# A change to a kernel

A Trainium2 kernel in raw Bass. Each change is traced through the code before it is run; then its result is given, and at the end why.

## The inputs

From the reference program:

~~~python
D_MODEL = 1024
BATCH = 1
SEQ = 512
DEPTH = 2
D_MIX = D_MODEL
D_RNN = D_MIX // 2
RNN_HEADS = 8
RNN_BLOCK = D_RNN // RNN_HEADS
CONV_WIDTH = 4
CONV_PAD = (2, 1)
LRU_C = 8.0
GLA_HEADS = 4
GLA_DV_TOTAL = D_MIX - D_RNN
GLA_DK_TOTAL = GLA_DV_TOTAL // 2
GLA_DV = GLA_DV_TOTAL // GLA_HEADS
GLA_DK = GLA_DK_TOTAL // GLA_HEADS
GLA_RANK = 16
GLA_TAU = 16.0
GLA_CHUNK = 64
D_FF = ((8 * D_MODEL + 2) // 3 + 255) // 256 * 256
D_IN = 2 * D_RNN + 2 * GLA_DK_TOTAL + 2 * GLA_DV_TOTAL + 2 * GLA_RANK
RMS_EPS = 1e-6
kernel_name = 'hymba_rglru_gla_encoder'
_drawn_inputs = setup_inputs
def setup_inputs(seed: int = 0) -> dict:
    key = jax.random.key(seed)
    ks = jax.random.split(key, 24)
    L = DEPTH
    def nrm(k, shape, scale):
        return jax.random.normal(k, shape, jnp.float32) * scale
    def gain(k, shape):
        return 1.0 + nrm(k, shape, 0.02)
    u = jax.random.uniform(ks[10], (L, 2, D_RNN), jnp.float32, minval=0.9, maxval=0.999)
    a = u ** (1.0 / LRU_C)
    lam = jnp.log(a) - jnp.log1p(-a)
    return {
        'x': nrm(ks[0], (BATCH, SEQ, D_MODEL), 1.0),
        'mix_norm_pre': gain(ks[1], (L, D_MODEL)),
        'mix_norm_post': gain(ks[2], (L, D_MODEL)),
        'w_in': nrm(ks[3], (L, D_MODEL, D_IN), D_MODEL ** -0.5),
        'conv_w': nrm(ks[4], (L, CONV_WIDTH, D_RNN), CONV_WIDTH ** -0.5),
        'conv_b': nrm(ks[5], (L, D_RNN), 0.01),
        'lru_w_a': nrm(ks[6], (L, 2, RNN_HEADS, RNN_BLOCK, RNN_BLOCK), RNN_BLOCK ** -0.5),
        'lru_b_a': nrm(ks[7], (L, 2, D_RNN), 0.01),
        'lru_w_x': nrm(ks[8], (L, 2, RNN_HEADS, RNN_BLOCK, RNN_BLOCK), RNN_BLOCK ** -0.5),
        'lru_b_x': nrm(ks[9], (L, 2, D_RNN), 0.01),
        'lru_lambda': lam,
        'rnn_out_norm': gain(ks[11], (L, D_RNN)),
        'gla_w_gate': nrm(ks[12], (L, 2, GLA_RANK, GLA_DK_TOTAL), GLA_RANK ** -0.5),
        'gla_b_gate': nrm(ks[13], (L, 2, GLA_DK_TOTAL), 0.1),
        'gla_out_norm': gain(ks[14], (L, GLA_DV)),
        'w_out': nrm(ks[15], (L, D_MIX, D_MODEL), D_MIX ** -0.5),
        'ffn_norm_pre': gain(ks[16], (L, D_MODEL)),
        'ffn_norm_post': gain(ks[17], (L, D_MODEL)),
        'w_ffn_gate': nrm(ks[18], (L, D_MODEL, D_FF), D_MODEL ** -0.5),
        'w_ffn_up': nrm(ks[19], (L, D_MODEL, D_FF), D_MODEL ** -0.5),
        'w_ffn_down': nrm(ks[20], (L, D_FF, D_MODEL), D_FF ** -0.5),
    }
def setup_inputs(seed=0):
    import zlib
    import numpy as np
    out = dict(_drawn_inputs(seed))
    spreads = {}
    factors = {'lru_b_a': 28.504,
     'lru_b_x': 8.0,
     'rnn_out_norm': 8.666,
     'gla_out_norm': 14.314,
     'ffn_norm_post': 3.333}
    for name, (base, spread) in spreads.items():
        noise = np.random.default_rng([zlib.crc32(name.encode()), seed]).standard_normal(out[name].shape)
        drawn = base * np.exp(spread * noise) if base else spread * noise
        out[name] = __import__('jax').numpy.asarray(drawn.astype(out[name].dtype))
    for name, factor in factors.items():
        out[name] = (out[name] * factor).astype(out[name].dtype)
    return out
~~~

## The kernel

This version passes the check below. Parts that the changes do not touch are left out, as marked.

~~~python
from contextlib import ExitStack
import concourse.bass as bass
from concourse import mybir
ALU = mybir.AluOpType
ACT = mybir.ActivationFunctionType
F32 = mybir.dt.float32
F32R = mybir.dt.float32r
U8 = mybir.dt.uint8
BF16 = mybir.dt.bfloat16
P = 128
EPS = 1e-6
LRU_C = 8.0
TAU = 16.0
CHUNK = 64
class Signal:
    def __init__(self, sem, per_layer, before=0):
        self.sem, self.per_layer, self.before = sem, per_layer, before
    def after(self, layer, n):
        return layer * self.per_layer + (n + self.before)
def trunk(nc, x, mix_norm_pre, mix_norm_post, w_in, conv_w, conv_b, lru_w_a, lru_b_a, lru_w_x,
          lru_b_x, lru_lambda, rnn_out_norm, gla_w_gate, gla_b_gate, gla_out_norm, w_out,
          ffn_norm_pre, ffn_norm_post, w_ffn_gate, w_ffn_up, w_ffn_down, out):
    LAYERS, D, D_IN = w_in.shape
    SEQ = x.shape[1]
    D_FF = w_ffn_gate.shape[2]
    D_RNN = conv_w.shape[2]
    RANK, DK_ALL = gla_w_gate.shape[2:]
    DV = gla_out_norm.shape[1]
    HEADS = (D - D_RNN) // DV
    DK = DK_ALL // HEADS
    assert (x.shape[0], SEQ, D, D_RNN, DK, DV, RANK) == (1, 512, 1024, 512, 64, 128, 16)
    NC = D // P
    NS = SEQ // P
    NR = D_RNN // P
    NF = D_FF // P
    PAIRS = HEADS // 2
    NDP = 2 * PAIRS
    NCH = SEQ // CHUNK
# ... lines 39 to 41 left out
    XR, LR, QK, V, G, GR = 0, NR, NR + 1, NR + 5, NR + 9, NR + 13
    IN_COLS = [c * P for c in range(NR)] + [D_IN - P] + [q0 + c * P for c in range(4)] \
        + [v0 + c * P for c in range(HEADS)] + [g0 + c * P for c in range(HEADS)] \
        + [D_RNN + c * P for c in range(NR)]
    B_OUT = len(IN_COLS)
    B_FF = B_OUT + NC
    B_DOWN = B_FF + 2 * NF
    DOWN_UNITS = [8, 8, NF - 16]
    NB = B_DOWN + 3 * NC
    RAW, SPL = 2, 4
    GAP = SPL - 1
    assert B_OUT % SPL == 1 and NC % SPL == 0 and (2 * NF) % SPL == 0 and (3 * NC) % SPL == 0
    def slot(b, ring):
        return (b if b < B_OUT else b + GAP) % ring
    def loads_before(b):
        return sum(slot(a, RAW) == slot(b, RAW) for a in range(b))
    LOADS = [sum(slot(a, RAW) == s for a in range(NB)) for s in range(RAW)]
    def free_after(b, ring):
        return b if b == B_OUT else b - ring + 1
# ... lines 61 to 67 left out
    COL_TANH = n_rows
    COL_EXP = n_rows + 2 * NR
    n_cols = n_rows + 4 * NR
    ctx = ExitStack()
    with ctx:
        def sb(name, shape, dt=F32, stack=ctx):
            return stack.enter_context(nc.sbuf_tensor(name, shape, dt))
        def sem(name):
            return ctx.enter_context(nc.semaphore(name))
        def signal(name, per_layer, before=0):
            return Signal(sem(name), per_layer, before)
        xT = sb("xT", [P, NC, SEQ])
# ... lines 80 to 84 left out
        sq = sb("sq", [P, 2, SEQ])
        y32 = sb("y32", [P, 2, SEQ])
# ... lines 87 to 92 left out
        ident = sb("ident", [P, P])
        ones = sb("ones", [P, P])
# ... lines 95 to 97 left out
        pre_gain = sb("pre_gain", [P, LAYERS + 1, NC])
        next_gain = sb("next_gain", [P, NC])
# ... lines 100 to 105 left out
        def at(first, n):
            return mix[:, first:first + n, :]
# ... lines 108 to 126 left out
        xs = at(0, 8).rearrange("p t s -> p (t s)").rearrange("p (t d) -> p t d", t=NS)
        mask32 = mix[:, 8, 0:2 * P].rearrange("p (d i) -> p d i", d=2)
        prow = mix[0:n_rows, 9, 0:LAYERS * P].rearrange("r (l p) -> r l p", l=LAYERS)
        sp = mix[:, 10, 0:8 * LAYERS * 2 * NR].rearrange("p (n l k) -> p n l k", n=8, l=LAYERS)
        bank = [ctx.enter_context(nc.psum_tensor(f"bank{i}", [P, SEQ], F32)) for i in range(8)]
        FIRST = [0, 1, 2, 3]
        PROJ = [0, 1]
        LRU_BANKS = [2, 3, 4, 5]
        T_BANKS = [6, 2, 3, 4]
        U_BANKS = [[2, 3], [4, 5]]
        S_BANKS = [[0, 1], [4, 5]]
        O_BANKS = [6, 2, 3, 0]
        OUT_BANKS = [4, 5]
        STAT = 7
        loaded = [Signal(sem(f"loaded{s}"), 16 * LOADS[s]) for s in range(RAW)]
        hi_made = signal("hi_made", NB)
        lo_made = signal("lo_made", NB, RAW)
        block_used = signal("block_used", NB, SPL)
        s_par, s_out = sem("s_par"), sem("s_out")
        s_x = [sem(f"s_x{n}") for n in range(NC // 2)]
        lru_loaded, gla_loaded = signal("lru_loaded", 4 * 16), signal("gla_loaded", 2 * 16)
        const_made, masks_made = sem("const_made"), sem("masks_made")
        par_turned, pcol_made, gain_made, sp_step, sp_exp = (
            sem(n) for n in ("par_turned", "pcol_made", "gain_made", "sp_step", "sp_exp"))
        x_turned, y_turned, y_rows = sem("x_turned"), sem("y_turned"), sem("y_rows")
        par_made, lru_zeroed, scores_zeroed = signal("par_made", 2), signal("lru_zeroed", 2), signal("scores_zeroed", 1)
        x_made = signal("x_made", 2 * NC, NC)
        SQ_RNN, SQ_HEAD, SQ_POST, SQ_POST1, N_SQ = 0, 4, 8, 16, 24
        sq_made = signal("sq_made", N_SQ)
        xsq_made, xacc_made = signal("xsq_made", 2 * NC, NC), signal("xacc_made", 2 * (NC - 1), NC - 1)
        ST_RNN, ST_HEAD, ST_POST, ST_PRE1, ST_POST1, N_ST = 1, 5, 9, 10, 11, 12
        stat_mm = signal("stat_mm", N_ST)
        stat_read, rstd_made = signal("stat_read", 9, 1), signal("rstd_made", 9)
        H_Y, H_X1, H_X2 = 0, NC, 2 * NC
        y32_made, y_hi, y_lo = signal("y32_made", NC), signal("y_hi", 3 * NC, NC), signal("y_lo", 3 * NC, NC)
        head_scaled = signal("head_scaled", HEADS)
        m_made, m_scaled, acc_made = signal("m_made", 16, 2), signal("m_scaled", 16), signal("acc_made", 16)
        gate_scaled, silu_made, up_scaled, g32_made = (
            signal(n, NF) for n in ("gate_scaled", "silu_made", "up_scaled", "g32_made"))
        ghi_made, glo_made = signal("ghi_made", NF), signal("glo_made", NF)
        conv_step, in_made = signal("conv_step", 4 * NR), signal("in_made", B_OUT)
        lru_mm, lru_sig, tanh_made = signal("lru_mm", 16), signal("lru_sig", 16), signal("tanh_made", 8)
        z_mm, z_abs, z_min, z_exp, z_log = (
            signal(n, NDP, 1) for n in ("z_mm", "z_abs", "z_min", "z_exp", "z_log"))
# ... lines 171 to 182 left out
        U_GROUPS = [range(0, 4), range(4, NCH - 1)]
        u_mm, state_made = signal("u_mm", NDP * 2), signal("state_made", NDP * (NCH - 1) * 2)
        score_mm, score_kept, o_mm = signal("score_mm", 8), signal("score_kept", 8), signal("o_mm", HEADS)
        def chunk_of(d, j):
            return j if d == 0 else NCH - 1 - j
        block = ctx.enter_context(nc.Block())
        @block.sync
        def _(sp_eng):
            def load_block(l, b, s, src, units=8):
                gap = free_after(b, RAW) if isinstance(b, int) else b + (1 - RAW)
                sp_eng.wait_ge(lo_made.sem, lo_made.after(l, gap))
                sp_eng.dma_start(raw[:, s, 0:units * P].rearrange("p (k c) -> p k c", k=units),
                                 src).then_inc(loaded[s].sem, 16)
            def cols(w, l, c):
                return w[l, :, bass.ds(c, P)].rearrange("(k p) c -> p k c", p=P)
            for n, s_part in enumerate(s_x):
                part = slice(n * 2 * P, (n + 1) * 2 * P)
                sp_eng.dma_start(xs[:, :, part], x[0, :, part].rearrange("(t p) d -> p t d", p=P)) \
                    .then_inc(s_part, 16)
            for name, src in (("mix_pre", mix_norm_pre), ("mix_post", mix_norm_post),
                              ("ffn_pre", ffn_norm_pre), ("ffn_post", ffn_norm_post),
                              ("conv_b", conv_b), ("rnn_norm", rnn_out_norm), ("gla_norm", gla_out_norm)):
                n = src.shape[1] // P
                sp_eng.dma_start(prow[rows[name]:rows[name] + n, :, :],
                                 src.rearrange("l (t p) -> t l p", p=P)).then_inc(s_par, 16)
            for name, src in (("conv_w", conv_w), ("b_a", lru_b_a), ("b_x", lru_b_x),
                              ("lam", lru_lambda), ("gla_b", gla_b_gate)):
                n = src.shape[1] * src.shape[2] // P
                sp_eng.dma_start(prow[rows[name]:rows[name] + n, :, :],
                                 src.rearrange("l w (t p) -> (w t) l p", p=P)).then_inc(s_par, 16)
            with sp_eng.Fori(0, LAYERS) as l:
                for b in range(RAW):
                    load_block(l, b, slot(b, RAW), cols(w_in, l, IN_COLS[b]))
                sp_eng.wait_ge(lru_zeroed.sem, lru_zeroed.after(l, 2))
                for g, w in enumerate((lru_w_a, lru_w_x)):
                    for odd in range(2):
                        src = w[l].rearrange("r (t q) i j -> q i (r t) j", q=2)[odd]
                        dst = lru_w.rearrange("p g r t j -> p g (r t) j")
                        sp_eng.dma_start(dst[64 * odd:64 * odd + 64, g, :, 64 * odd:64 * odd + 64],
                                         src).then_inc(lru_loaded.sem, 16)
                for d in range(2):
                    sp_eng.dma_start(mix[96 + RANK * d:96 + RANK * (d + 1), 33, d * DK_ALL:(d + 1) * DK_ALL],
                                     gla_w_gate[l, d]).then_inc(gla_loaded.sem, 16)
                for b in range(RAW, B_OUT):
                    load_block(l, b, slot(b, RAW), cols(w_in, l, IN_COLS[b]))
                for c in range(NC):
                    load_block(l, B_OUT + c, slot(B_OUT + c, RAW), cols(w_out, l, c * P))
                with sp_eng.Fori(0, NF // 2) as i:
                    for j in range(2):
                        load_block(l, i * 4 + (B_FF + 2 * j), 0, cols(w_ffn_gate, l, i * (2 * P) + j * P))
                        load_block(l, i * 4 + (B_FF + 2 * j + 1), 1, cols(w_ffn_up, l, i * (2 * P) + j * P))
                for c in range(NC):
                    k = 0
                    for j, units in enumerate(DOWN_UNITS):
                        b = B_DOWN + 3 * c + j
                        load_block(l, b, slot(b, RAW), w_ffn_down[l, k * P:(k + units) * P, bass.ds(c * P, P)]
                                   .rearrange("(k p) c -> p k c", p=P), units)
                        k += units
            for n in range(2 * NS):
                half, t = divmod(n, NS)
                sp_eng.wait_ge(y_rows, n + 1)
                sp_eng.dma_start(out[0, t * P:(t + 1) * P, half * 512:(half + 1) * 512],
                                 xs[:, t, half * 512:(half + 1) * 512]).then_inc(s_out, 16)
            sp_eng.wait_ge(s_out, 16 * 2 * NS)
        @block.gpsimd
        def _(pool):
            pool.memset(ones[:], 1.0).then_inc(const_made, 1)
            pool.memset(ident[:], 0.0).then_inc(const_made, 1)
            pool.memset(pre_gain[:, LAYERS, :], 0.0).then_inc(const_made, 1)
            pool.memset(reset[:], 1.0).then_inc(const_made, 1)
            pool.memset(mask32, 1.0).then_inc(const_made, 1)
            pool.wait_ge(const_made, 5)
            pool.affine_select(out=ident[:], in_=ident[:], compare_op=ALU.not_equal, fill=1.0, base=0,
                               pattern=[[-1, P]], channel_multiplier=1).then_inc(const_made, 1)
            pool.memset(reset[:].rearrange("p (n t) -> p n t", t=CHUNK)[:, :, 0:1], 0.0).then_inc(const_made, 1)
            for d in range(2):
                pool.affine_select(out=mask32[:, d, :], in_=mask32[:, d, :], compare_op=ALU.is_ge, fill=0.0, base=0,
                                   pattern=[[1 - 2 * d, P]], channel_multiplier=2 * d - 1).then_inc(const_made, 1)
            pool.wait_ge(const_made, 9)
            for d in range(2):
                pool.memset(mask32[64 * d:64 * d + 64, d, 64 * (1 - d):64 * (1 - d) + 64], 0.0).then_inc(const_made, 1)
            pool.wait_ge(const_made, 11)
            pool.memset(started[:], 0.0).then_inc(lo_made.sem, RAW)
            def rest(l, b, b_slot, s, units=8):
                pool.wait_ge(hi_made.sem, hi_made.after(l, b + 1))
                pool.wait_ge(block_used.sem, block_used.after(l, b_slot))
                pool.tensor_tensor(w_lo[:, s, 0:units * P], raw[:, s % RAW, 0:units * P],
                                   w_hi[:, s, 0:units * P].bitcast(F32), ALU.subtract).then_inc(lo_made.sem, 1)
            def rest_of(l, b, units=8):
                rest(l, b, free_after(b, SPL), slot(b, SPL), units)
            def sum_squares(l, n_sq, n_acc):
                for c in range(1, NC):
                    pool.wait_ge(xsq_made.sem, xsq_made.after(l, n_sq + c + 1))
                    if c > 1:
                        pool.wait_ge(xacc_made.sem, xacc_made.after(l, n_acc + c - 1))
                    pool.tensor_tensor(y32[:, 0, :], sq[:, 0, :] if c == 1 else y32[:, 0, :], sq[:, c % 2, :],
                                       ALU.add).then_inc(xacc_made.sem, 1)
            sum_squares(0, -NC, 1 - NC)
            with pool.Fori(0, LAYERS) as l:
                for b in range(B_OUT + NC + SPL):
                    rest_of(l, b)
                sum_squares(l, 0, 0)
                with pool.Fori(1, NF // 2) as i:
                    for j in range(4):
                        b = i * 4 + (B_FF + j)
                        rest(l, b, b + (1 - SPL), j)
                for b in range(B_DOWN, NB):
                    rest_of(l, b, DOWN_UNITS[(b - B_DOWN) % 3])
                sum_squares(l, NC, NC - 1)
        @block.scalar
        def _(act):
            def head(l, b, s, n_loads, gap, units=8):
                ring = loaded[s % RAW]
                act.wait_ge(ring.sem, ring.after(l, n_loads * 16 + 16))
                act.wait_ge(block_used.sem, block_used.after(l, gap))
                act.activation(w_hi[:, s, 0:units * P], raw[:, s % RAW, 0:units * P],
                               ACT.Copy).then_inc(hi_made.sem, 1)
            def head_of(l, b, units=8):
                head(l, b, slot(b, SPL), loads_before(b), free_after(b, SPL), units)
            def inverse_rms(l, n, mms, features, dst=rstd):
                act.wait_ge(stat_mm.sem, stat_mm.after(l, mms))
                act.activation(dst[:], bank[STAT][:], ACT.Ln, bias=EPS, scale=1.0 / features) \
                    .then_inc(stat_read.sem, 1)
                act.wait_ge(stat_read.sem, stat_read.after(l, n + 1))
                act.activation(dst[:], dst[:], ACT.Exp, scale=-0.5).then_inc(rstd_made.sem, 1)
            def split_and_square_x(l, n_x, n_acc, gain):
                for c in range(NC):
                    act.wait_ge(x_made.sem, x_made.after(l, n_x + c + 1))
                    act.activation(h_hi[:, c, :], xT[:, c, :], ACT.Copy, scale=gain(c)).then_inc(y_hi.sem, 1)
                    if c >= 2:
                        act.wait_ge(xacc_made.sem, xacc_made.after(l, n_acc + max(1, c - 2)))
                    act.activation(sq[:, c % 2, :], xT[:, c, :], ACT.Square).then_inc(xsq_made.sem, 1)
            def split_hi(l, c, n):
                act.wait_ge(y32_made.sem, y32_made.after(l, n + 1))
                act.activation(h_hi[:, c, :], y32[:, c % 2, :], ACT.Copy).then_inc(y_hi.sem, 1)
            def square_of_output(l, c, n_acc):
                act.wait_ge(m_made.sem, m_made.after(l, n_acc + c + 1))
                if c >= 2:
                    act.wait_ge(acc_made.sem, acc_made.after(l, n_acc + c - 1))
                act.activation(sq[:, c % 2, :], m[:, c, :], ACT.Square).then_inc(sq_made.sem, 1)
            act.wait_ge(const_made, 1)
            for n, signalled in enumerate((stat_read, z_abs, z_exp, z_log)):
                act.activation(begun[:, n:n + 1], ones[:, 0:1], ACT.Copy).then_inc(signalled.sem, 1)
            act.wait_ge(pcol_made, LAYERS)
            act.activation(sp[:, 0], pcol[:, :, rows["lam"]:rows["lam"] + 2 * NR], ACT.Abs).then_inc(sp_exp, 1)
            act.wait_ge(sp_exp, 1)
            act.activation(sp[:, 1], sp[:, 0], ACT.Exp, scale=-1.0).then_inc(sp_exp, 1)
            act.wait_ge(gain_made, 1)
            split_and_square_x(0, -NC, 1 - NC, lambda c: pre_gain[:, 0, c:c + 1])
            with act.Fori(0, LAYERS) as l:
                for b in range(SPL):
                    head_of(l, b)
                inverse_rms(l, 0, 1, D, rstd_h)
                for b in range(SPL, QK + 4 + SPL - 1):
                    head_of(l, b)
# ... lines 338 to 352 left out
                    act.wait_ge(z_min.sem, z_min.after(l, k + 1))
                    act.activation(qe[:, k, :], bank[T_BANKS[k]][:], ACT.Abs,
                                   bias=par[:, rows["gla_b"] + k:rows["gla_b"] + k + 1]).then_inc(z_abs.sem, 1)
                act.wait_ge(z_abs.sem, z_abs.after(l, NDP))
                act.activation(qe, qe, ACT.Exp, scale=-1.0).then_inc(z_exp.sem, NDP)
                head_of(l, V + 4)
                act.wait_ge(z_exp.sem, z_exp.after(l, NDP))
# ... lines 360 to 387 left out
                act.activation(gate_r, gate_r, ACT.Gelu_apprx_tanh).then_inc(gelu_made.sem, 1)
                head_of(l, B_OUT)
                head_of(l, B_OUT + 1)
                act.wait_ge(yrnn_made.sem, yrnn_made.after(l, 1))
                for c in range(NR):
                    if c >= 2:
                        act.wait_ge(stat_mm.sem, stat_mm.after(l, ST_RNN + c - 1))
                    act.activation(sq[:, c % 2, :], y_rnn[:, c, :], ACT.Square).then_inc(sq_made.sem, 1)
                inverse_rms(l, 1, ST_HEAD, D_RNN)
# ... lines 397 to 410 left out
                split_hi(l, NC - 1, NC - 1)
                for c in range(NC):
                    head_of(l, B_OUT + c + SPL)
                    square_of_output(l, c, 0)
                inverse_rms(l, 6, ST_POST + 1, D)
                split_and_square_x(l, 0, 0, lambda c: par[:, rows["ffn_pre"] + c:rows["ffn_pre"] + c + 1])
                inverse_rms(l, 7, ST_PRE1 + 1, D, rstd_h)
                with act.Fori(0, NF // 2) as i:
                    for j in range(2):
                        f = i * 2 + j
                        b = i * 4 + (B_FF + SPL + 2 * j)
# ... lines 422 to 429 left out
                for b in range(B_DOWN + SPL, NB):
                    head_of(l, b, DOWN_UNITS[(b - B_DOWN) % 3])
                    c, n = divmod(b - SPL - B_DOWN, 3)
                    if n == 2:
                        square_of_output(l, c, NC)
                square_of_output(l, NC - 2, NC)
                square_of_output(l, NC - 1, NC)
                inverse_rms(l, 8, N_ST, D)
                split_and_square_x(l, NC, NC - 1, lambda c: next_gain[:, c:c + 1])
        @block.tensor
        def _(pe):
            def passes(psum, s, unit, a_hi, a_lo, first, last):
                hi, lo = (w[:, s, unit * P:(unit + 1) * P] for w in (w_hi, w_lo))
                pe.matmul(psum, hi, a_hi, start=first, stop=False)
                pe.matmul(psum, hi, a_lo, start=False, stop=False)
                return pe.matmul(psum, lo, a_hi, start=False, stop=last)
            def project(l, b, s, psum, n_h=None):
                pe.wait_ge(lo_made.sem, lo_made.after(l, b + 1))
                if n_h is not None:
                    pe.wait_ge(y_lo.sem, y_lo.after(l, n_h))
                for k in range(NC):
                    last = passes(bank[psum][:], s, k, h_hi[:, k, :], h_lo[:, k, :], k == 0, k == NC - 1)
                last.then_inc(block_used.sem, 1)
            def project_first(l, b, n_h, n_acc, n_read):
                early = NC - 2
                pe.wait_ge(lo_made.sem, lo_made.after(l, b + SPL))
                for k in range(early):
                    pe.wait_ge(y_lo.sem, y_lo.after(l, n_h + k + 1))
                    for n in range(SPL):
                        passes(bank[FIRST[n]][:], n, k, h_hi[:, k, :], h_lo[:, k, :], k == 0, False)
                pe.wait_ge(y_lo.sem, y_lo.after(l, n_h + NC))
                for n in range(SPL):
                    for k in range(early, NC):
                        last = passes(bank[FIRST[n]][:], n, k, h_hi[:, k, :], h_lo[:, k, :], False, k == NC - 1)
                    last.then_inc(block_used.sem, 1)
                    if n == 1:
                        stat(l, n_read, y32[:, 0, :], xacc_made.sem, xacc_made.after(l, n_acc), True, True)
            def stat(l, n_read, src, wait_sem, wait_value, first, last):
                if first:
                    pe.wait_ge(stat_read.sem, stat_read.after(l, n_read))
                pe.wait_ge(wait_sem, wait_value)
                pe.matmul(bank[STAT][:], ones[:], src, start=first, stop=last).then_inc(stat_mm.sem, 1)
            def turn4(dst, srcs, size=P):
                for i, src in enumerate(srcs):
                    last = pe.transpose(dst[:, i * P:(i + 1) * P], src, ident[:])
                return last
            pe.wait_ge(const_made, 6)
            pe.wait_ge(s_par, 16 * 12)
            for l in range(LAYERS):
                pe.transpose(bank[2 + l][:, 0:n_rows], prow[:, l, :], ident[0:n_rows, 0:n_rows]).then_inc(par_turned, 1)
            for c in range(NC):
                pe.wait_ge(s_x[c // 2], 16)
                if c >= 2:
                    pe.wait_ge(x_made.sem, c - 1)
                for t in range(NS):
                    last = pe.transpose(bank[PROJ[c % 2]][:, t * P:(t + 1) * P], xs[:, t, c * P:(c + 1) * P], ident[:])
                    if c == 0 and t == 0:
                        last.then_inc(block_used.sem, SPL)
                    if c == 0 and t == 1:
                        last.then_inc(z_mm.sem, z_mm.before)
                last.then_inc(x_turned, 1)
            with pe.Fori(0, LAYERS) as l:
                def project_in(b):
                    if b < V:
                        pe.wait_ge(in_made.sem, in_made.after(l, b % 2 + 1 if b < QK + 1 else b - 1))
                    else:
                        pe.wait_ge(in_made.sem, in_made.after(l, b - 1))
                    project(l, b, slot(b, SPL), PROJ[b % 2])
# ... lines 498 to 545 left out
                def score(h):
                    pair, odd = divmod(h, 2)
                    if h >= 2:
                        pe.wait_ge(score_kept.sem, score_kept.after(l, 2 * (h - 1)))
                    for d in range(2):
                        for t in range(NS):
                            a, b = (z[DK * odd:DK * odd + DK, d * PAIRS + pair, t * P:(t + 1) * P] for z in (ke, qe))
                            last = pe.matmul(bank[S_BANKS[odd][d]][:, t * P:(t + 1) * P], a, b, start=True, stop=True)
                        last.then_inc(score_mm.sem, 1)
# ... lines 555 to 571 left out
                def head_stat(h):
                    stat(l, 2 + h, sq[:, h % 2, :], sq_made.sem, sq_made.after(l, SQ_HEAD + h + 1), True, True)
                def project_out(b, ks):
                    for k in ks:
                        pe.wait_ge(y_lo.sem, y_lo.after(l, H_Y + k + 1))
                        last = passes(bank[OUT_BANKS[(b - B_OUT) % 2]][:], slot(b, SPL), k, h_hi[:, k, :], h_lo[:, k, :],
                                      k == 0, k == NC - 1)
                    if k == NC - 1:
                        last.then_inc(block_used.sem, 1)
# ... lines 581 to 601 left out
                for b in range(B_OUT + 2, B_FF):
                    pe.wait_ge(m_made.sem, m_made.after(l, b - B_OUT - 1))
                    pe.wait_ge(lo_made.sem, lo_made.after(l, b + 1))
                    project_out(b, range(NC))
                stat(l, 6, y32[:, 0, :], acc_made.sem, acc_made.after(l, NC), True, True)
                project_first(l, B_FF, H_X1, NC - 1, 7)
                with pe.Fori(1, NF // 2) as i:
                    for j in range(2):
# ... lines 610 to 613 left out
                with pe.Fori(0, NC // 4) as i:
                    for j in range(4):
# ... lines 616 to 618 left out
                        for n, units in enumerate(DOWN_UNITS):
                            pe.wait_ge(lo_made.sem, lo_made.after(l, i * 12 + (B_DOWN + 3 * j + n + 1)))
                            pe.wait_ge(glo_made.sem, glo_made.after(l, k + units - (n == 2)))
                            for u in range(units):
# ... lines 623 to 625 left out
                                              k == 0, k == NF - 1)
                                k += 1
                            last.then_inc(block_used.sem, 1)
                stat(l, 8, y32[:, 0, :], acc_made.sem, acc_made.after(l, 2 * NC), True, True)
            for n in range(2 * NS):
                half, t = divmod(n, NS)
                if t == 0:
# ... lines 633 to 638 left out
        def _(dve):
            def rest_of_x(l, c, n, gain):
                dve.wait_ge(y_hi.sem, y_hi.after(l, n + c + 1))
                dve.scalar_tensor_tensor(h_lo[:, c, :], xT[:, c, :], gain, h_hi[:, c, :].bitcast(F32),
                                         ALU.mult, ALU.subtract).then_inc(y_lo.sem, 1)
# ... lines 644 to 654 left out
            for c in range(NC + 1):
                if c < NC:
                    dve.wait_ge(x_turned, c + 1)
                    dve.tensor_copy(xT[:, c, :], bank[PROJ[c % 2]][:]).then_inc(x_made.sem, 1)
                if c:
                    rest_of_x(0, c - 1, -NC, pre_gain[:, 0, c - 1:c])
            done = [0]
            def step(ins):
                done[0] += 1
                ins.then_inc(sp_step, 1)
                dve.wait_ge(sp_step, done[0])
# ... lines 666 to 682 left out
            def col(name, k=0):
                k += rows[name]
                return par[:, k:k + 1]
            def split_lo(l, c, n):
                dve.wait_ge(y_hi.sem, y_hi.after(l, n + 1))
                dve.tensor_tensor(h_lo[:, c, :], y32[:, c % 2, :], h_hi[:, c, :].bitcast(F32),
                                  ALU.subtract).then_inc(y_lo.sem, 1)
            def normalise(l, n, chunks, src, gain, n_rstd):
                dve.wait_ge(rstd_made.sem, rstd_made.after(l, n_rstd + 1))
                for c in range(chunks):
                    if c >= 2:
                        dve.wait_ge(y_lo.sem, y_lo.after(l, n + c - 1))
                    dve.scalar_tensor_tensor(y32[:, c % 2, :], src[:, c, :], col(gain, c), rstd[:],
                                             ALU.mult, ALU.mult).then_inc(y32_made.sem, 1)
                    if c:
                        split_lo(l, c - 1, n + c - 1)
                split_lo(l, chunks - 1, n + chunks - 1)
            def take_output(l, c, b, psum, n, n_sq):
                dve.wait_ge(block_used.sem, block_used.after(l, b + 1))
                dve.tensor_copy(m[:, c, :], bank[psum][:]).then_inc(m_made.sem, 1)
                dve.wait_ge(sq_made.sem, sq_made.after(l, n_sq + c + 1))
                if c == 0:
                    dve.tensor_copy(y32[:, 0, :], sq[:, 0, :]).then_inc(acc_made.sem, 1)
                else:
                    dve.wait_ge(acc_made.sem, acc_made.after(l, n + c))
                    dve.tensor_tensor(y32[:, 0, :], y32[:, 0, :], sq[:, c % 2, :], ALU.add).then_inc(acc_made.sem, 1)
            def add_branch(l, n, gain, n_rstd, n_h, h_gain):
                dve.wait_ge(rstd_made.sem, rstd_made.after(l, n_rstd + 1))
                dve.wait_ge(m_made.sem, m_made.after(l, n + NC))
                for c in range(NC + 2):
                    if c < NC:
                        dve.scalar_tensor_tensor(m[:, c, :], m[:, c, :], col(gain, c), rstd[:],
                                                 ALU.mult, ALU.mult).then_inc(m_scaled.sem, 1)
                    if 1 <= c <= NC:
                        dve.wait_ge(m_scaled.sem, m_scaled.after(l, n + c))
                        dve.tensor_tensor(xT[:, c - 1, :], xT[:, c - 1, :], m[:, c - 1, :],
                                          ALU.add).then_inc(x_made.sem, 1)
                    if c >= 2:
                        rest_of_x(l, c - 2, n_h, h_gain(c - 2))
            with dve.Fori(0, LAYERS) as l:
                dve.wait_ge(y_lo.sem, y_lo.after(l, 0))
# ... lines 724 to 729 left out
                def take_in(b, dst, psum=None):
                    rows_ = slice(96, P) if b == LR else slice(0, P)
                    dve.wait_ge(block_used.sem, block_used.after(l, b + 1))
                    dve.tensor_tensor(dst, bank[PROJ[b % 2] if psum is None else psum][rows_, :], rstd_h[rows_, :],
                                      ALU.mult).then_inc(in_made.sem, 1)
# ... lines 735 to 767 left out
                def group(z, d):
                    return z[:, d * NR:(d + 1) * NR, :]
# ... lines 770 to 842 left out
                def keep(h):
                    if h >= 2:
                        dve.wait_ge(o_mm.sem, o_mm.after(l, h - 1))
                    for d in range(2):
                        dve.wait_ge(score_mm.sem, score_mm.after(l, 2 * h + d + 1))
                        dve.tensor_copy(carrier[:, 2 * h + d:2 * h + d + 1], ones[:, 0:1])
                        dve.copy_predicated(scores[:, 2 * d + h % 2, :].rearrange("p (t i) -> p t i", t=NS),
                                            mask[:, d:d + 1, :].to_broadcast([P, NS, P]), bank[S_BANKS[h % 2][d]][:].rearrange("p (t i) -> p t i", t=NS)) \
                            .then_inc(score_kept.sem, 1)
# ... lines 852 to 890 left out
                            .then_inc(glo_made.sem, 1)
                dve.wait_ge(glo_made.sem, glo_made.after(l, NF))
                for c in range(NC):
                    take_output(l, c, B_DOWN + 3 * c + 2, OUT_BANKS[c % 2], NC, SQ_POST1)
                add_branch(l, NC, "ffn_post", 8, H_X2, lambda c: next_gain[:, c:c + 1])
            for n in range(2 * NS):
                half, t = divmod(n, NS)
                dve.wait_ge(y_turned, n + 1)
                dve.tensor_copy(xs[:, t, half * 512:(half + 1) * 512], bank[n % 4][:]).then_inc(y_rows, 1)
_INS = ['x', 'mix_norm_pre', 'mix_norm_post', 'w_in', 'conv_w', 'conv_b', 'lru_w_a', 'lru_b_a', 'lru_w_x',
        'lru_b_x', 'lru_lambda', 'rnn_out_norm', 'gla_w_gate', 'gla_b_gate', 'gla_out_norm', 'w_out',
        'ffn_norm_pre', 'ffn_norm_post', 'w_ffn_gate', 'w_ffn_up', 'w_ffn_down']
def kernel(**inputs):
# ... lines 904 to 908 left out
    for name in _INS:
        a = np.ascontiguousarray(inputs[name])
        arrays[f"in_{name}"] = a
        args.append(nc.dram_tensor(f"in_{name}", a.shape, mybir.dt.from_np(a.dtype), kind="ExternalInput").ap())
    shape = arrays["in_x"].shape
    args.append(nc.dram_tensor("out_x", shape, F32, kind="ExternalOutput").ap())
# ... lines 915 to 918 left out
~~~

## The check

Each version is built for the chip and then run in the instruction-level simulator with its race detector on. The run must end, and the outputs must be finite and agree with the reference within bounds. A version can fail by a data race, a semaphore race, a deadlock, NaN or inf, wrong values, a read of memory that it has not written, or a refusal by the build. The simulator fills memory that was never written with NaN and refuses most reads of bytes that still belong to an earlier tile.

## Change 1, to the kernel above

~~~diff
--- before.py
+++ after.py
@@ -12,6 +12,8 @@
 LRU_C = 8.0
 TAU = 16.0
 CHUNK = 64
+EXP_LN = "natural_log_exp_and_others"
+SILU = "silu_and_others"
 class Signal:
     def __init__(self, sem, per_layer, before=0):
         self.sem, self.per_layer, self.before = sem, per_layer, before
@@ -129,6 +131,7 @@
         prow = mix[0:n_rows, 9, 0:LAYERS * P].rearrange("r (l p) -> r l p", l=LAYERS)
         sp = mix[:, 10, 0:8 * LAYERS * 2 * NR].rearrange("p (n l k) -> p n l k", n=8, l=LAYERS)
         bank = [ctx.enter_context(nc.psum_tensor(f"bank{i}", [P, SEQ], F32)) for i in range(8)]
+        X_BANKS = [4, 5]
         FIRST = [0, 1, 2, 3]
         PROJ = [0, 1]
         LRU_BANKS = [2, 3, 4, 5]
@@ -154,13 +157,13 @@
         SQ_RNN, SQ_HEAD, SQ_POST, SQ_POST1, N_SQ = 0, 4, 8, 16, 24
         sq_made = signal("sq_made", N_SQ)
         xsq_made, xacc_made = signal("xsq_made", 2 * NC, NC), signal("xacc_made", 2 * (NC - 1), NC - 1)
-        ST_RNN, ST_HEAD, ST_POST, ST_PRE1, ST_POST1, N_ST = 1, 5, 9, 10, 11, 12
+        ST_RNN, ST_HEAD, ST_POST, ST_PRE1, ST_POST1, N_ST = 1, 5, 9, 11, 12, 14
         stat_mm = signal("stat_mm", N_ST)
         stat_read, rstd_made = signal("stat_read", 9, 1), signal("rstd_made", 9)
         H_Y, H_X1, H_X2 = 0, NC, 2 * NC
         y32_made, y_hi, y_lo = signal("y32_made", NC), signal("y_hi", 3 * NC, NC), signal("y_lo", 3 * NC, NC)
         head_scaled = signal("head_scaled", HEADS)
-        m_made, m_scaled, acc_made = signal("m_made", 16, 2), signal("m_scaled", 16), signal("acc_made", 16)
+        m_made, m_scaled, acc_made = signal("m_made", 16, 2), signal("m_scaled", 16), signal("acc_made", 2 * (NC - 1))
         gate_scaled, silu_made, up_scaled, g32_made = (
             signal(n, NF) for n in ("gate_scaled", "silu_made", "up_scaled", "g32_made"))
         ghi_made, glo_made = signal("ghi_made", NF), signal("glo_made", NF)
@@ -195,10 +198,15 @@
                                  src).then_inc(loaded[s].sem, 16)
             def cols(w, l, c):
                 return w[l, :, bass.ds(c, P)].rearrange("(k p) c -> p k c", p=P)
-            for n, s_part in enumerate(s_x):
+            def first_blocks(l, layer):
+                for b in range(RAW):
+                    load_block(l, b, slot(b, RAW), cols(w_in, layer, IN_COLS[b]))
+            def load_x(n):
                 part = slice(n * 2 * P, (n + 1) * 2 * P)
                 sp_eng.dma_start(xs[:, :, part], x[0, :, part].rearrange("(t p) d -> p t d", p=P)) \
-                    .then_inc(s_part, 16)
+                    .then_inc(s_x[n], 16)
+            first_blocks(0, 0)
+            load_x(0)
             for name, src in (("mix_pre", mix_norm_pre), ("mix_post", mix_norm_post),
                               ("ffn_pre", ffn_norm_pre), ("ffn_post", ffn_norm_post),
                               ("conv_b", conv_b), ("rnn_norm", rnn_out_norm), ("gla_norm", gla_out_norm)):
@@ -210,8 +218,10 @@
                 n = src.shape[1] * src.shape[2] // P
                 sp_eng.dma_start(prow[rows[name]:rows[name] + n, :, :],
                                  src.rearrange("l w (t p) -> (w t) l p", p=P)).then_inc(s_par, 16)
+            for n in range(1, NC // 2):
+                load_x(n)
             with sp_eng.Fori(0, LAYERS) as l:
-                for b in range(RAW):
+                for b in range(RAW, LR):
                     load_block(l, b, slot(b, RAW), cols(w_in, l, IN_COLS[b]))
                 sp_eng.wait_ge(lru_zeroed.sem, lru_zeroed.after(l, 2))
                 for g, w in enumerate((lru_w_a, lru_w_x)):
@@ -223,7 +233,7 @@
                 for d in range(2):
                     sp_eng.dma_start(mix[96 + RANK * d:96 + RANK * (d + 1), 33, d * DK_ALL:(d + 1) * DK_ALL],
                                      gla_w_gate[l, d]).then_inc(gla_loaded.sem, 16)
-                for b in range(RAW, B_OUT):
+                for b in range(LR, B_OUT):
                     load_block(l, b, slot(b, RAW), cols(w_in, l, IN_COLS[b]))
                 for c in range(NC):
                     load_block(l, B_OUT + c, slot(B_OUT + c, RAW), cols(w_out, l, c * P))
@@ -238,6 +248,9 @@
                         load_block(l, b, slot(b, RAW), w_ffn_down[l, k * P:(k + units) * P, bass.ds(c * P, P)]
                                    .rearrange("(k p) c -> p k c", p=P), units)
                         k += units
+                with sp_eng.If(l < LAYERS - 1):
+                    first_blocks(l + 1, nc.s_assert_within(
+                        l + 1, 1, LAYERS - 1, skip_runtime_bounds_check_because="the last layer is left out"))
             for n in range(2 * NS):
                 half, t = divmod(n, NS)
                 sp_eng.wait_ge(y_rows, n + 1)
@@ -246,6 +259,7 @@
             sp_eng.wait_ge(s_out, 16 * 2 * NS)
         @block.gpsimd
         def _(pool):
+            pool.memset(started[:], 0.0).then_inc(lo_made.sem, RAW)
             pool.memset(ones[:], 1.0).then_inc(const_made, 1)
             pool.memset(ident[:], 0.0).then_inc(const_made, 1)
             pool.memset(pre_gain[:, LAYERS, :], 0.0).then_inc(const_made, 1)
@@ -262,7 +276,6 @@
             for d in range(2):
                 pool.memset(mask32[64 * d:64 * d + 64, d, 64 * (1 - d):64 * (1 - d) + 64], 0.0).then_inc(const_made, 1)
             pool.wait_ge(const_made, 11)
-            pool.memset(started[:], 0.0).then_inc(lo_made.sem, RAW)
             def rest(l, b, b_slot, s, units=8):
                 pool.wait_ge(hi_made.sem, hi_made.after(l, b + 1))
                 pool.wait_ge(block_used.sem, block_used.after(l, b_slot))
@@ -277,9 +290,13 @@
                         pool.wait_ge(xacc_made.sem, xacc_made.after(l, n_acc + c - 1))
                     pool.tensor_tensor(y32[:, 0, :], sq[:, 0, :] if c == 1 else y32[:, 0, :], sq[:, c % 2, :],
                                        ALU.add).then_inc(xacc_made.sem, 1)
+            def first_blocks(l):
+                for b in range(SPL):
+                    rest_of(l, b)
+            first_blocks(0)
             sum_squares(0, -NC, 1 - NC)
             with pool.Fori(0, LAYERS) as l:
-                for b in range(B_OUT + NC + SPL):
+                for b in range(SPL, B_OUT + NC + SPL):
                     rest_of(l, b)
                 sum_squares(l, 0, 0)
                 with pool.Fori(1, NF // 2) as i:
@@ -288,7 +305,9 @@
                         rest(l, b, b + (1 - SPL), j)
                 for b in range(B_DOWN, NB):
                     rest_of(l, b, DOWN_UNITS[(b - B_DOWN) % 3])
-                sum_squares(l, NC, NC - 1)
+                with pool.If(l < LAYERS - 1):
+                    first_blocks(l + 1)
+                    sum_squares(l, NC, NC - 1)
         @block.scalar
         def _(act):
             def head(l, b, s, n_loads, gap, units=8):
@@ -305,8 +324,10 @@
                     .then_inc(stat_read.sem, 1)
                 act.wait_ge(stat_read.sem, stat_read.after(l, n + 1))
                 act.activation(dst[:], dst[:], ACT.Exp, scale=-0.5).then_inc(rstd_made.sem, 1)
-            def split_and_square_x(l, n_x, n_acc, gain):
+            def split_and_square_x(l, n_x, n_acc, gain, blocks={}):
                 for c in range(NC):
+                    if c in blocks:
+                        head_of(l, blocks[c])
                     act.wait_ge(x_made.sem, x_made.after(l, n_x + c + 1))
                     act.activation(h_hi[:, c, :], xT[:, c, :], ACT.Copy, scale=gain(c)).then_inc(y_hi.sem, 1)
                     if c >= 2:
@@ -315,23 +336,28 @@
             def split_hi(l, c, n):
                 act.wait_ge(y32_made.sem, y32_made.after(l, n + 1))
                 act.activation(h_hi[:, c, :], y32[:, c % 2, :], ACT.Copy).then_inc(y_hi.sem, 1)
-            def square_of_output(l, c, n_acc):
-                act.wait_ge(m_made.sem, m_made.after(l, n_acc + c + 1))
+            def square_of_output(l, c, n_m, n_acc):
+                act.wait_ge(m_made.sem, m_made.after(l, n_m + c + 1))
                 if c >= 2:
                     act.wait_ge(acc_made.sem, acc_made.after(l, n_acc + c - 1))
                 act.activation(sq[:, c % 2, :], m[:, c, :], ACT.Square).then_inc(sq_made.sem, 1)
+            def square_of_last(l, n_acc):
+                act.wait_ge(block_used.sem, block_used.after(l, NB if n_acc else B_FF))
+                act.wait_ge(acc_made.sem, acc_made.after(l, n_acc + NC - 2))
+                act.activation(sq[:, (NC - 1) % 2, :], bank[OUT_BANKS[(NC - 1) % 2]][:], ACT.Square) \
+                    .then_inc(sq_made.sem, 1)
+            act.preload_act_table_set(EXP_LN)
             act.wait_ge(const_made, 1)
             for n, signalled in enumerate((stat_read, z_abs, z_exp, z_log)):
                 act.activation(begun[:, n:n + 1], ones[:, 0:1], ACT.Copy).then_inc(signalled.sem, 1)
-            act.wait_ge(pcol_made, LAYERS)
+            for b in range(RAW):
+                head_of(0, b)
+            act.wait_ge(gain_made, 1)
+            split_and_square_x(0, -NC, 1 - NC, lambda c: pre_gain[:, 0, c:c + 1], {1: 2, 2: 3})
             act.activation(sp[:, 0], pcol[:, :, rows["lam"]:rows["lam"] + 2 * NR], ACT.Abs).then_inc(sp_exp, 1)
             act.wait_ge(sp_exp, 1)
             act.activation(sp[:, 1], sp[:, 0], ACT.Exp, scale=-1.0).then_inc(sp_exp, 1)
-            act.wait_ge(gain_made, 1)
-            split_and_square_x(0, -NC, 1 - NC, lambda c: pre_gain[:, 0, c:c + 1])
             with act.Fori(0, LAYERS) as l:
-                for b in range(SPL):
-                    head_of(l, b)
                 inverse_rms(l, 0, 1, D, rstd_h)
                 for b in range(SPL, QK + 4 + SPL - 1):
                     head_of(l, b)
@@ -353,6 +379,7 @@
                     act.wait_ge(z_min.sem, z_min.after(l, k + 1))
                     act.activation(qe[:, k, :], bank[T_BANKS[k]][:], ACT.Abs,
                                    bias=par[:, rows["gla_b"] + k:rows["gla_b"] + k + 1]).then_inc(z_abs.sem, 1)
+                act.preload_act_table_set(EXP_LN)
                 act.wait_ge(z_abs.sem, z_abs.after(l, NDP))
                 act.activation(qe, qe, ACT.Exp, scale=-1.0).then_inc(z_exp.sem, NDP)
                 head_of(l, V + 4)
@@ -388,6 +415,7 @@
                 act.activation(gate_r, gate_r, ACT.Gelu_apprx_tanh).then_inc(gelu_made.sem, 1)
                 head_of(l, B_OUT)
                 head_of(l, B_OUT + 1)
+                act.preload_act_table_set(EXP_LN)
                 act.wait_ge(yrnn_made.sem, yrnn_made.after(l, 1))
                 for c in range(NR):
                     if c >= 2:
@@ -411,10 +439,11 @@
                 split_hi(l, NC - 1, NC - 1)
                 for c in range(NC):
                     head_of(l, B_OUT + c + SPL)
-                    square_of_output(l, c, 0)
-                inverse_rms(l, 6, ST_POST + 1, D)
+                    square_of_output(l, c, 0, 0) if c < NC - 1 else square_of_last(l, 0)
+                inverse_rms(l, 6, ST_POST + 2, D)
                 split_and_square_x(l, 0, 0, lambda c: par[:, rows["ffn_pre"] + c:rows["ffn_pre"] + c + 1])
                 inverse_rms(l, 7, ST_PRE1 + 1, D, rstd_h)
+                act.preload_act_table_set(SILU)
                 with act.Fori(0, NF // 2) as i:
                     for j in range(2):
                         f = i * 2 + j
@@ -431,9 +460,17 @@
                     head_of(l, b, DOWN_UNITS[(b - B_DOWN) % 3])
                     c, n = divmod(b - SPL - B_DOWN, 3)
                     if n == 2:
-                        square_of_output(l, c, NC)
-                square_of_output(l, NC - 2, NC)
-                square_of_output(l, NC - 1, NC)
+                        square_of_output(l, c, NC, NC - 1)
+                act.preload_act_table_set(EXP_LN)
+                with act.If(l < LAYERS - 1):
+                    head_of(l + 1, 0)
+                square_of_output(l, NC - 2, NC, NC - 1)
+                with act.If(l < LAYERS - 1):
+                    head_of(l + 1, 1)
+                    head_of(l + 1, 2)
+                square_of_last(l, NC - 1)
+                with act.If(l < LAYERS - 1):
+                    head_of(l + 1, 3)
                 inverse_rms(l, 8, N_ST, D)
                 split_and_square_x(l, NC, NC - 1, lambda c: next_gain[:, c:c + 1])
         @block.tensor
@@ -473,6 +510,9 @@
                 for i, src in enumerate(srcs):
                     last = pe.transpose(dst[:, i * P:(i + 1) * P], src, ident[:])
                 return last
+            pe.wait_ge(const_made, 1)
+            pe.matmul(bank[6][:, 0:P], ones[:], ones[:], start=True, stop=True).then_inc(block_used.sem, SPL)
+            pe.matmul(bank[6][:, 0:P], ones[:], ones[:], start=True, stop=True).then_inc(z_mm.sem, z_mm.before)
             pe.wait_ge(const_made, 6)
             pe.wait_ge(s_par, 16 * 12)
             for l in range(LAYERS):
@@ -482,11 +522,7 @@
                 if c >= 2:
                     pe.wait_ge(x_made.sem, c - 1)
                 for t in range(NS):
-                    last = pe.transpose(bank[PROJ[c % 2]][:, t * P:(t + 1) * P], xs[:, t, c * P:(c + 1) * P], ident[:])
-                    if c == 0 and t == 0:
-                        last.then_inc(block_used.sem, SPL)
-                    if c == 0 and t == 1:
-                        last.then_inc(z_mm.sem, z_mm.before)
+                    last = pe.transpose(bank[X_BANKS[c % 2]][:, t * P:(t + 1) * P], xs[:, t, c * P:(c + 1) * P], ident[:])
                 last.then_inc(x_turned, 1)
             with pe.Fori(0, LAYERS) as l:
                 def project_in(b):
@@ -603,7 +639,8 @@
                     pe.wait_ge(m_made.sem, m_made.after(l, b - B_OUT - 1))
                     pe.wait_ge(lo_made.sem, lo_made.after(l, b + 1))
                     project_out(b, range(NC))
-                stat(l, 6, y32[:, 0, :], acc_made.sem, acc_made.after(l, NC), True, True)
+                stat(l, 6, y32[:, 0, :], acc_made.sem, acc_made.after(l, NC - 1), True, False)
+                stat(l, 6, sq[:, (NC - 1) % 2, :], sq_made.sem, sq_made.after(l, SQ_POST + NC), False, True)
                 project_first(l, B_FF, H_X1, NC - 1, 7)
                 with pe.Fori(1, NF // 2) as i:
                     for j in range(2):
@@ -626,7 +663,8 @@
                                               k == 0, k == NF - 1)
                                 k += 1
                             last.then_inc(block_used.sem, 1)
-                stat(l, 8, y32[:, 0, :], acc_made.sem, acc_made.after(l, 2 * NC), True, True)
+                stat(l, 8, y32[:, 0, :], acc_made.sem, acc_made.after(l, 2 * (NC - 1)), True, False)
+                stat(l, 8, sq[:, (NC - 1) % 2, :], sq_made.sem, sq_made.after(l, SQ_POST1 + NC), False, True)
             for n in range(2 * NS):
                 half, t = divmod(n, NS)
                 if t == 0:
@@ -655,7 +693,7 @@
             for c in range(NC + 1):
                 if c < NC:
                     dve.wait_ge(x_turned, c + 1)
-                    dve.tensor_copy(xT[:, c, :], bank[PROJ[c % 2]][:]).then_inc(x_made.sem, 1)
+                    dve.tensor_copy(xT[:, c, :], bank[X_BANKS[c % 2]][:]).then_inc(x_made.sem, 1)
                 if c:
                     rest_of_x(0, c - 1, -NC, pre_gain[:, 0, c - 1:c])
             done = [0]
@@ -699,7 +737,11 @@
                 split_lo(l, chunks - 1, n + chunks - 1)
             def take_output(l, c, b, psum, n, n_sq):
                 dve.wait_ge(block_used.sem, block_used.after(l, b + 1))
+                if c == NC - 1:
+                    dve.wait_ge(sq_made.sem, sq_made.after(l, n_sq + NC))
                 dve.tensor_copy(m[:, c, :], bank[psum][:]).then_inc(m_made.sem, 1)
+                if c == NC - 1:
+                    return
                 dve.wait_ge(sq_made.sem, sq_made.after(l, n_sq + c + 1))
                 if c == 0:
                     dve.tensor_copy(y32[:, 0, :], sq[:, 0, :]).then_inc(acc_made.sem, 1)
@@ -891,7 +933,7 @@
                             .then_inc(glo_made.sem, 1)
                 dve.wait_ge(glo_made.sem, glo_made.after(l, NF))
                 for c in range(NC):
-                    take_output(l, c, B_DOWN + 3 * c + 2, OUT_BANKS[c % 2], NC, SQ_POST1)
+                    take_output(l, c, B_DOWN + 3 * c + 2, OUT_BANKS[c % 2], NC - 1, SQ_POST1)
                 add_branch(l, NC, "ffn_post", 8, H_X2, lambda c: next_gain[:, c:c + 1])
             for n in range(2 * NS):
                 half, t = divmod(n, NS)
~~~

### Trace

1. The diff, in order.
- Two table-set names are added, with `act.preload_act_table_set` at several places on the scalar engine.
- `X_BANKS = [4, 5]` replaces `PROJ` (0, 1) for turning x at the start, on both PE and DVE.
- `ST_*` are renumbered for two more stat matmuls. `acc_made` drops from 16 to 14 per layer.
- SP: blocks 0 and 1 of layer 0 load before x. The loop loads 2 and 3, then the LRU weights, then 4 onwards. The tail loads blocks 0 and 1 of `l + 1` under `If`.
- Pool: the `started` memset moves first. `first_blocks(0)` precedes the loop. `first_blocks(l + 1)` and the closing `sum_squares(l, NC, NC - 1)` go under `If(l < LAYERS - 1)`.
- ACT: heads move earlier, `sp` work moves after the first x split, and `square_of_last` squares straight from PSUM.
- PE: two matmuls of `ones` into bank 6 give the opening increments of `block_used` and `z_mm`. Each post stat becomes two matmuls.
- DVE: `take_output` skips the accumulation for c = 7 and waits for its square before copying.

2. Opening loads. NF = 22, B_OUT = 21, B_FF = 29, B_DOWN = 73, NB = 97. Block 0 waits `lo_made` >= 0 + (-1) + 2 = 1 and block 1 waits >= 2. `pool.memset(started[:], 0.0).then_inc(lo_made.sem, RAW)` gives 2 and is now Pool's first instruction. Both pass. Block 2 waits for 3, which is `rest` of block 0. That needs `hi_made` >= 1 and `block_used` >= 1. The new `pe.matmul(bank[6]...).then_inc(block_used.sem, SPL)` supplies 4, after `pe.wait_ge(const_made, 1)`, whose first increment is the memset of `ones`. Closed.

3. Can ACT stall in the first split? `{1: 2, 2: 3}` puts head 2 before chunk 1 and head 3 before chunk 2. Load 2 depends on Pool's `rest` of block 0, and load 3 on that of block 1. ACT made those two heads before the split. Pool's `sum_squares` follows `first_blocks(0)`, which needs heads 2 and 3. ACT's first `xacc_made` wait is at c = 2, after head 3. No cycle is formed.

4. Moved `sp` reads. The wait on `pcol_made` is gone, leaving `act.wait_ge(gain_made, 1)`. The DVE lines that make `pcol` and `pre_gain` are left out, so how `gain_made` follows `pcol_made` is not shown and no fault is charged here. The printed x loop on DVE precedes the `sp_step` helper, so the later `sp` work does not visibly block it.

5. Banks. The parameter transposes use banks 2 and 3, x uses 4 and 5, the opening matmuls use 6. The x transpose for c >= 2 waits `x_made` >= c - 1, so bank 4 at c = 2 waits for the copy of chunk 0. `FIRST` (0 to 3) starts after `y_lo`, which follows the DVE copies on DVE. No two engines meet in 4 or 5.

6. Stat counts. 1 + 4 + 4 = 9, two for post 0 make 11, pre 1 makes 12, two for post 1 make 14. The waits are `ST_POST + 2` = 11, `ST_PRE1 + 1` = 12, `N_ST` = 14. In bank 7 the first matmul has start True and the second False with no other stat between. As the Trainium skill's PSUM page says, a matmul without the first flag adds where the bits are set, so the sum is right. These agree.

7. `square_of_last`. For the output projection it waits `block_used.after(l, 29)`, the last `w_out` block; for down it waits 97. It writes `sq[:, 1, :]` after `acc_made` n_acc + 6, meaning chunk 5 was added. It reads bank 5 while DVE could read it too; same-bank reads by two engines collide. DVE's `if c == NC - 1: dve.wait_ge(sq_made...)` precedes its copy, so the reads are ordered. DVE then returns, giving 7 sums per group and 14 per layer, matching `acc_made`.

8. Heads for layer 1 at the end of layer 0. Head 0 waits `block_used.after(1, -3)` = 97 - 3 + 4 = 98, which is 94 blocks of layer 0, so block 93 in slot 0 is released. That is c = 6, n = 2. Heads 1, 2, 3 need 94, 95, 96. PE's matmuls for c = 7 need `lo` of blocks 94 to 96, whose heads ACT has made, and chunk 5's square, made in the loop at b = 94. Head 2 needs load 2, which follows Pool's `rest` of block 0 of layer 1. This chain moves forward.

9. Removed work in the last layer: who waited for it? Pool now has
`with pool.If(l < LAYERS - 1): first_blocks(l + 1); sum_squares(l, NC, NC - 1)`.
ACT still ends each trip with `split_and_square_x(l, NC, NC - 1, lambda c: next_gain[:, c:c + 1])` at loop level, after the block `with act.If(l < LAYERS - 1): head_of(l + 1, 3)` has closed and after `inverse_rms(l, 8, ...)`. So it also runs at l = 1.

Inside it, for c >= 2: `act.wait_ge(xacc_made.sem, xacc_made.after(l, n_acc + max(1, c - 2)))`. `xacc_made` has 14 per layer and 7 before. At l = 1, c = 2 the value is 14 + (7 + 1) + 7 = 29.

Increments: only `sum_squares` raises `xacc_made`, 7 per call (c = 1 to 7). Before the loop 7; layer 0 gives 7 + 7; layer 1 gives only `sum_squares(l, 0, 0)`, 7. The total is 28.

10. Is 29 really never reached? Every increment printed with `xacc_made.sem` is in that one Pool helper; PE only waits on it. A hidden ACT increment would also break the per-layer count of 14 on which the other waits rest. At l = 0 the same wait is 0 + 8 + 7 = 15, met by the layer 0 call, which is why the first trip survives.

11. Consequence. ACT has issued `h_hi` for chunks 0, 1 and 2 of layer 1's closing split and then stops before the square of chunk 2. DVE's `add_branch(l, NC, ..., H_X2, ...)` calls `rest_of_x(l, c - 2, ...)`, which waits `y_hi` for each chunk. At loop c = 5 it needs chunk 3, which ACT never makes. DVE never leaves the layer loop, `y_rows` never rises, and SP stays in `sp_eng.wait_ge(y_rows, n + 1)`. The output cannot finish.

12. Remaining places. In the last layer SP, Pool and ACT all skip the heads of `l + 1` under the same condition, so those counts agree. `preload_act_table_set` and `s_assert_within` are builder calls whose behaviour is not shown; nothing printed condemns them.

13. Weighing. No earlier race or wrong count turned up. The wait for 29 against a total of 28 holds on every schedule. The forecast is a hang in the last layer, with ACT waiting on `xacc_made` and DVE, PE and SP behind it.

Verdict before the run: it deadlocks (chance of passing: 3 in 100).

### Result

The version deadlocked.

~~~text
DeadlockException: Deadlock detected!
simulate(): machine quiescent with 9 timeline(s) still parked — deadlock:
  The program has branches, so an instruction said to be still to come may never run.
  Core 0: ACT is stuck at I-2017 (Activation, kernel.py:335): xacc_made (Sem129) is 28 and must be >= 29. Everything found on this core that adds to it has run; PL I-1077 (TensorTensor, kernel.py:291) is the last in program order.
  Core 0: DVE is stuck at I-5104 (TensorScalarPtr, kernel.py:680): y_hi (Sem134) is 51 and must be >= 52. ACT I-1476 (Activation, kernel.py:338) adds 1 on each pass of its loop, and ACT is stuck in that loop at I-2017; 23 more instructions would add to it.
  Core 0: SP is stuck at I-580 (DMACopy, kernel.py:257): y_rows (Sem122) is 0 and must be >= 1. DVE I-5134 (TensorCopy, kernel.py:941) would add 1, but comes 17 instructions after I-5104, where DVE is stuck; 7 more instructions would add to it.
  Core 0: PL is stuck at I-5163 (EventSemaphore): barrier_Pool_Activation_PE_DVE_SP_gather (Sem96) is 0 and must be >= 4. SP I-5160 (Drain, just after kernel.py:257) would add 1, but comes 9 instructions after I-580, where SP is stuck; 3 more instructions would add to it.
  Core 0: PE is stuck at I-4103 (EventSemaphore, just before kernel.py:511): x_made (Sem126) is 37 and 
~~~

## Trying a fix

Step 9 found it: `xacc_made` is 28 and the closing split's square of chunk 2 needs 29. The message's `y_hi` at 51 against 52 matches step 11. Pool must supply `sum_squares(l, NC, NC - 1)` on every trip, since ACT's split is unconditional and DVE needs its `h_hi`.

~~~diff
--- before.py
+++ after.py
@@ -308,5 +308,5 @@
                 with pool.If(l < LAYERS - 1):
                     first_blocks(l + 1)
-                    sum_squares(l, NC, NC - 1)
+                sum_squares(l, NC, NC - 1)
         @block.scalar
         def _(act):
~~~

Pool then adds 7 more in layer 1, so `xacc_made` ends at 35; ACT's last wait is 14 + 8 + 7 + 5 = 34. Pool's sums wait on `xsq_made`, which ACT raises only after `inverse_rms(l, 8, ...)`, so `y32` and `sq` are free of the stat matmuls. The next-layer heads stay under their condition. The remaining risk is a race that the hang hid, perhaps beside left-out lines such as those that make `gain_made`; it weighs little. Chance of passing: 88 in 100.

The patched version passed the check.

The run confirms that the restored sum ends the hang and that no race lay behind it in the simulator; the patched version was not run on a chip. The patch cures the fault and gives up one part of the change, the skipped sum in the last layer. The forecast's "14 + 8 + 7 + 5 = 34" is wrong: the last wait is 14 + (7 + 5) + 7 = 33. "Pool must supply" holds only while the split stays unconditional.

## Why change 1 failed

An unconditional wait whose value grows on every trip needs its increments on every trip, the last included. The rule comes from the code's own counts: `Signal.after` charges the same number per layer. Before the change Pool's closing sum ran in both layers and brought the total to 35. A chip would hang too, since the Trainium skill's hang page lists unsatisfiable semaphore waits as a cause; not run.

The trace in hindsight. The forecast was right. Steps 9, 10 and 11 decided it, and their counts hold. The result also fits step 8: ACT passed layer 0's early heads and reached layer 1's closing split. Step 8's claim that PE's matmuls for c = 7 need chunk 5's square rests on left-out lines; the printed wait for `w_out`, on `m_made`, asks for chunk 5's copy, which DVE makes before it waits for that square. Step 4 rested on left-out `pcol` and `gain_made` lines, and step 12 left the builder calls open; the patched version passed with both unchanged. The trace named no second fault, and the patched version showed none.

To carry over. When work for a following layer is put under a condition on one engine, list every semaphore it raised and check, in the last trip with real numbers, that each wait on it, on any engine, is under the same condition or still met.
